# A change to a kernel

A Trainium2 kernel in Tile. Each change is traced through the code before it is run; then its result is given, and at the end why.

## The reference

~~~python
import math
import jax, jax.numpy as jnp
from jax import lax
import numpy as np
D_MODEL = 1024
BATCH = 1
SEQ = 256
DEPTH = 2
N_A = DEPTH // 2
N_B = DEPTH - N_A
CONV_W = 3
N_HEADS = 16
HEAD_DIM = D_MODEL // N_HEADS
ATT_DIM = N_HEADS * HEAD_DIM
MOBA_BLOCK = 256
MOBA_TOP_K = 3
Q_CHUNK = 128
N_BUCKETS = 32
MAX_EXACT = N_BUCKETS // 2
REL_MAX_DIST = 128
D_FF = 2816
FFN_CONV_W = 3
EPS = 1e-6
NEG = -1e30
kernel_name = "yoco_shortconv_moba_convglu"
def rms_norm(x, g):
    xf = x.astype(jnp.float32)
    y = xf * lax.rsqrt(jnp.mean(xf * xf, axis=-1, keepdims=True) + EPS)
    return (y * g.astype(jnp.float32)).astype(x.dtype)
def causal_dwconv(x, w):
    c = x.shape[-1]
    width = w.shape[0]
    return lax.conv_general_dilated(
        x, w[:, None, :].astype(x.dtype), window_strides=(1,),
        padding=[(width - 1, 0)], dimension_numbers=("NWC", "WIO", "NWC"),
        feature_group_count=c)
def short_conv_mixer(h, w_in, conv_w, w_out):
    b_gate, c_gate, hx = jnp.split(h @ w_in, 3, axis=-1)
    return (b_gate * causal_dwconv(c_gate * hx, conv_w)) @ w_out
def conv_glu_ffn(h, w_up, conv_w, conv_b, w_down):
    u = causal_dwconv(h @ w_up, conv_w) + conv_b
    g, v = jnp.split(u, 2, axis=-1)
    return (jax.nn.silu(g) * v) @ w_down
def rel_bucket(dist):
    n = jnp.maximum(dist, 0)
    is_small = n < MAX_EXACT
    nf = jnp.maximum(n, 1).astype(jnp.float32)
    large = MAX_EXACT + (jnp.log(nf / MAX_EXACT) / math.log(REL_MAX_DIST / MAX_EXACT)
                         * (N_BUCKETS - MAX_EXACT)).astype(jnp.int32)
    large = jnp.minimum(large, N_BUCKETS - 1)
    return jnp.where(is_small, n, large)
def shared_kv(x, kv_norm, w_k, w_v):
    h = rms_norm(x, kv_norm)
    bsz, s, _ = h.shape
    nbp = -(-s // MOBA_BLOCK)
    pad = nbp * MOBA_BLOCK - s
    k = (h @ w_k).reshape(bsz, s, N_HEADS, HEAD_DIM)
    v = (h @ w_v).reshape(bsz, s, N_HEADS, HEAD_DIM)
    k = jnp.pad(k, ((0, 0), (0, pad), (0, 0), (0, 0)))
    v = jnp.pad(v, ((0, 0), (0, pad), (0, 0), (0, 0)))
    k_blk = k.reshape(bsz, nbp, MOBA_BLOCK, N_HEADS, HEAD_DIM).transpose(0, 3, 1, 2, 4)
    v_blk = v.reshape(bsz, nbp, MOBA_BLOCK, N_HEADS, HEAD_DIM).transpose(0, 3, 1, 2, 4)
    count = jnp.clip(s - jnp.arange(nbp) * MOBA_BLOCK, 1, MOBA_BLOCK).astype(jnp.float32)
    k_mean = (k_blk.astype(jnp.float32).sum(axis=3) / count[:, None]).astype(k.dtype)
    return k_blk, v_blk, k_mean
def moba_attention(h, w_q, w_o, k_blk, v_blk, k_mean, rel_bias):
    bsz, s, _ = h.shape
    q = (h @ w_q).reshape(bsz, s, N_HEADS, HEAD_DIM).transpose(0, 2, 1, 3)
    nbp = k_blk.shape[2]
    k_sel = min(MOBA_TOP_K, nbp)
    n_chunks = s // Q_CHUNK
    scale = HEAD_DIM ** -0.5
    rb_t = rel_bias.T
    hi = jnp.arange(N_HEADS)
    own_slot = jnp.arange(k_sel + 1) == k_sel
    in_blk = jnp.arange(MOBA_BLOCK)
    def one_chunk(i):
        b = i // n_chunks
        q0 = (i % n_chunks) * Q_CHUNK
        qc = lax.dynamic_slice(q, (b, 0, q0, 0), (1, N_HEADS, Q_CHUNK, HEAD_DIM))[0]
        kb = lax.dynamic_index_in_dim(k_blk, b, 0, keepdims=False)
        vb = lax.dynamic_index_in_dim(v_blk, b, 0, keepdims=False)
        km = lax.dynamic_index_in_dim(k_mean, b, 0, keepdims=False)
        q_pos = q0 + jnp.arange(Q_CHUNK)
        own = q_pos // MOBA_BLOCK
        gate = jnp.einsum("hqd,hnd->hqn", qc, km).astype(jnp.float32)
        past = jnp.arange(nbp)[None, :] < own[:, None]
        gate = jnp.where(past[None], gate, NEG)
        _, top = lax.top_k(gate, k_sel)
        own_b = jnp.broadcast_to(own[None, :, None], (N_HEADS, Q_CHUNK, 1))
        idx = jnp.concatenate([top, own_b.astype(top.dtype)], axis=-1)
        kg = kb[hi[:, None, None], idx]
        vg = vb[hi[:, None, None], idx]
        sc = jnp.einsum("hqd,hqnkd->hqnk", qc, kg).astype(jnp.float32) * scale
        k_pos = idx[..., None] * MOBA_BLOCK + in_blk
        dist = q_pos[None, :, None, None] - k_pos
        sc = sc + rb_t[hi[:, None, None, None], rel_bucket(dist)].astype(jnp.float32)
        valid = jnp.where(own_slot[None, None, :, None], dist >= 0,
                          (idx < own[None, :, None])[..., None])
        sc = jnp.where(valid, sc, NEG)
        p = jax.nn.softmax(sc.reshape(N_HEADS, Q_CHUNK, -1), axis=-1).reshape(sc.shape)
        return jnp.einsum("hqnk,hqnkd->hqd", p.astype(vg.dtype), vg)
    o = lax.map(one_chunk, jnp.arange(bsz * n_chunks))
    o = o.reshape(bsz, n_chunks, N_HEADS, Q_CHUNK, HEAD_DIM).transpose(0, 1, 3, 2, 4)
    return o.reshape(bsz, s, ATT_DIM) @ w_o
def setup_inputs(seed: int = 0) -> dict:
    key = jax.random.key(seed)
    ks = jax.random.split(key, 20)
    f32 = jnp.float32
    nrm = lambda k, shape, sc: (jax.random.normal(k, shape, f32) * sc)
    gain = lambda k, shape: 1.0 + 0.05 * jax.random.normal(k, shape, f32)
    return {
        "x": jax.random.normal(ks[0], (BATCH, SEQ, D_MODEL), f32),
        "a_norm": gain(ks[1], (N_A, D_MODEL)),
        "a_w_in": nrm(ks[2], (N_A, D_MODEL, 3 * D_MODEL), D_MODEL ** -0.5),
        "a_conv": nrm(ks[3], (N_A, CONV_W, D_MODEL), CONV_W ** -0.5),
        "a_w_out": nrm(ks[4], (N_A, D_MODEL, D_MODEL), D_MODEL ** -0.5),
        "kv_norm": gain(ks[5], (D_MODEL,)),
        "w_k": nrm(ks[6], (D_MODEL, ATT_DIM), D_MODEL ** -0.5),
        "w_v": nrm(ks[7], (D_MODEL, ATT_DIM), D_MODEL ** -0.5),
        "b_norm": gain(ks[8], (N_B, D_MODEL)),
        "b_w_q": nrm(ks[9], (N_B, D_MODEL, ATT_DIM), D_MODEL ** -0.5),
        "b_w_o": nrm(ks[10], (N_B, ATT_DIM, D_MODEL), ATT_DIM ** -0.5),
        "rel_bias": nrm(ks[11], (N_BUCKETS, N_HEADS), 0.5),
        "f_norm": gain(ks[12], (DEPTH, D_MODEL)),
        "f_w_up": nrm(ks[13], (DEPTH, D_MODEL, 2 * D_FF), D_MODEL ** -0.5),
        "f_conv": nrm(ks[14], (DEPTH, FFN_CONV_W, 2 * D_FF), FFN_CONV_W ** -0.5),
        "f_conv_b": nrm(ks[15], (DEPTH, 2 * D_FF), 0.02),
        "f_w_down": nrm(ks[16], (DEPTH, D_FF, D_MODEL), D_FF ** -0.5),
        "final_norm": gain(ks[17], (D_MODEL,)),
    }
def reference(x, a_norm, a_w_in, a_conv, a_w_out, kv_norm, w_k, w_v, b_norm, b_w_q,
              b_w_o, rel_bias, f_norm, f_w_up, f_conv, f_conv_b, f_w_down, final_norm):
    k_blk = v_blk = k_mean = None
    for layer in range(DEPTH):
        if layer < N_A:
            i = layer
            x = x + short_conv_mixer(rms_norm(x, a_norm[i]), a_w_in[i], a_conv[i], a_w_out[i])
        else:
            if layer == N_A:
                k_blk, v_blk, k_mean = shared_kv(x, kv_norm, w_k, w_v)
            j = layer - N_A
            x = x + moba_attention(rms_norm(x, b_norm[j]), b_w_q[j], b_w_o[j],
                                   k_blk, v_blk, k_mean, rel_bias)
        x = x + conv_glu_ffn(rms_norm(x, f_norm[layer]), f_w_up[layer], f_conv[layer],
                             f_conv_b[layer], f_w_down[layer])
    return rms_norm(x, final_norm)
_drawn_inputs = setup_inputs
def setup_inputs(seed=0):
    import zlib
    import numpy as np
    out = dict(_drawn_inputs(seed))
    spreads = {}
    factors = {'kv_norm': 5.23, 'b_norm': 8.0, 'f_conv_b': 3.465}
    for name, (base, spread) in spreads.items():
        noise = np.random.default_rng([zlib.crc32(name.encode()), seed]).standard_normal(out[name].shape)
        drawn = base * np.exp(spread * noise) if base else spread * noise
        out[name] = __import__('jax').numpy.asarray(drawn.astype(out[name].dtype))
    for name, factor in factors.items():
        out[name] = (out[name] * factor).astype(out[name].dtype)
    return out
~~~

## The kernel

This version passes the check below.

~~~python
import math
from contextlib import ExitStack
import numpy as np
import concourse.bass as bass
import concourse.tile as tile
from concourse import mybir
from concourse._compat import with_exitstack
from concourse.masks import make_identity
F32 = mybir.dt.float32
F32R = mybir.dt.float32r
I32 = mybir.dt.int32
AF = mybir.ActivationFunctionType
OP = mybir.AluOpType
S = 256
D = 1024
KT = D // 128
NH = 16
FF = 2816
FJ = FF // 128
EPS = 1e-6
NEG = -1e30
N_BUCKETS = 32
MAX_EXACT = 16
REL_MAX_DIST = 128
BIG = 2 * KT * 128
SMALL = KT * 128
P_AN, P_KVN, P_BN, P_FN, P_FIN, P_CONV, P_FCW, P_FCB = 0, 8, 16, 24, 40, 48, 72, 336
P_ALL = 424
OUT_SHAPE = (S, D)
def f32(ap):
    return ap.bitcast(F32)
@with_exitstack
def yoco_kernel(ctx: ExitStack, tc: tile.TileContext, t: dict, out: bass.AP):
    nc = tc.nc
    V, A, G, PE = nc.vector, nc.scalar, nc.gpsimd, nc.tensor
    const = ctx.enter_context(tc.tile_pool(name="const", bufs=1))
    wpool = ctx.enter_context(tc.tile_pool(name="wpool", bufs=1))
    act = ctx.enter_context(tc.tile_pool(name="act", bufs=2))
    tmp = ctx.enter_context(tc.tile_pool(name="tmp", bufs=2))
    dram = ctx.enter_context(tc.tile_pool(name="dram", bufs=1, space=bass.MemoryType.DRAM))
    psum = ctx.enter_context(tc.tile_pool(name="psum", bufs=1, space=bass.MemoryType.PSUM))
    ctx.enter_context(tc.manual_schedule())
    RAW_BUFS = {"B": 3, "S": 3}
    by_tag = {"B": [], "S": []}
    ptr = {"B": [0, 0], "S": [0, 0]}
    class Unit:
        def __init__(self, src, n, slots=(0, 1, 2)):
            self.src, self.n, self.tag = src, n, "B" if n == BIG else "S"
            self.raw = self.hi = self.lo = None
            self.used = False
            mine = by_tag[self.tag]
            self.at = len(mine)
            last = {s: max([u.at for u in mine if u.slot == s], default=-1) for s in slots}
            self.slot = min(slots, key=lambda s: (last[s], s))
            self.prev = mine[last[self.slot]] if last[self.slot] >= 0 else None
            mine.append(self)
        def load(self, part=0, parts=1):
            if self.raw is None:
                self.raw = wpool.tile([128, self.n], F32, name="raw" + self.tag, bufs=RAW_BUFS[self.tag])
            c = slice(part * self.n // parts, (part + 1) * self.n // parts)
            nc.sync.dma_start(self.raw[:, c], self.src[:, c])
        def split_hi(self, part=0, parts=1):
            if self.hi is None:
                self.hi = wpool.tile([128, self.n], F32R, name=f"hi{self.tag}{self.slot}")
            c = slice(part * self.n // parts, (part + 1) * self.n // parts)
            A.activation(self.hi[:, c], self.raw[:, c], AF.Copy)
        def split_lo(self, part=0, parts=1):
            if self.lo is None:
                self.lo = wpool.tile([128, self.n], F32R, name=f"lo{self.tag}{self.slot}")
            c = slice(part * self.n // parts, (part + 1) * self.n // parts)
            V.tensor_sub(self.lo[:, c], self.raw[:, c], f32(self.hi[:, c]))
        def v(self, part, m):
            return part.rearrange("p (a m c) -> p a m c", m=m, c=self.n // (m * KT))
    def hi(tag, part=0, parts=1):
        n = ptr[tag][0]
        if n < len(by_tag[tag]) and (by_tag[tag][n].prev is None or by_tag[tag][n].prev.used):
            by_tag[tag][n].split_hi(part, parts)
            ptr[tag][0] += part == parts - 1
    def lo(tag, part=0, parts=1):
        n = ptr[tag][1]
        if n < len(by_tag[tag]) and by_tag[tag][n].hi is not None:
            by_tag[tag][n].split_lo(part, parts)
            if part == parts - 1:
                ptr[tag][1] += 1
                if n + RAW_BUFS[tag] < len(by_tag[tag]):
                    by_tag[tag][n + RAW_BUFS[tag]].load()
    MC = [Unit(t["w_mc"][j], BIG) for j in range(KT)]
    MB, MO = [], []
    for j in range(KT):
        MB.append(Unit(t["w_mb"][j], SMALL))
        if j >= 3:
            MO += [Unit(t["w_mo"][i], SMALL) for i in ((0, 1) if j == 3 else (j - 2,))]
    MO += [Unit(t["w_mo"][j], SMALL) for j in (KT - 2, KT - 1)]
    UP, DN = [None, None], [None, None]
    UP[0] = [Unit(t["w_up"][0, i], BIG) for i in range(FJ)]
    DN[0] = [Unit(t["w_dn"][0, i], SMALL) for i in range(FJ)]
    heads = [("v", 0), ("v", 1), ("v", 2)] + [("q", j) for j in range(KT)] + [("v", 3)]
    WH = {k: Unit(t["w_v" if k[0] == "v" else "w_qk"][k[1]], BIG, (0, 1)) for k in heads}
    WO = [Unit(t["w_o"][j], SMALL) for j in range(KT)]
    UP[1] = [Unit(t["w_up"][1, i], BIG, (0, 1) if i < 2 else (0, 1, 2)) for i in range(FJ)]
    DN[1] = [Unit(t["w_dn"][1, i], SMALL) for i in range(FJ)]
    ones = const.tile([128, 128], F32, name="ones")
    G.memset(ones, 1.0)
    warm = psum.tile([128, 512], F32, name="misc", bufs=1)
    for _ in range(10):
        PE.matmul(warm[:, :128], ones, ones, start=True, stop=True)
    first = const.tile([128, 1], F32, name="first")
    A.activation(first, ones[:, 0:1], AF.Copy)
    xT = act.tile([128, KT, S], F32, name="xres", bufs=1)
    pk = const.tile([128, P_ALL], F32, name="pk")
    nc.scalar.dma_start(pk[:, :P_FCW], t["pk"][:, :P_FCW])
    for q in range(4):
        nc.sync.dma_start(xT[:, 2 * q:2 * q + 2, :], t["xT"][:, 2 * q:2 * q + 2, :])
        MC[0].load(q, 4)
        MB[0].load(q, 4)
    for q in range(4):
        MC[1].load(q, 4)
    MB[1].load()
    MC[2].load()
    for u in by_tag["S"][2:RAW_BUFS["S"]]:
        u.load()
    nc.sync.dma_start(pk[:, P_FCW:], t["pk"][:, P_FCW:])
    rb = tmp.tile([33, NH], F32, name="rb", bufs=1)
    nc.sync.dma_start(rb, t["rb"])
    hot = tmp.tile([33, 384], F32, name="hot", tag="sc", bufs=3)
    nc.sync.dma_start(hot, t["hot"])
    ident = const.tile([128, 128], F32, name="ident")
    make_identity(nc, ident)
    def par(c, k=0):
        return pk[:, c + k:c + k + 1]
    def mm3(o, wh, wl, xh, xl, start, stop):
        PE.matmul(o, wh, xh, start=start, stop=False, skip_group_check=True)
        PE.matmul(o, wh, xl, start=False, stop=False, skip_group_check=True)
        PE.matmul(o, wl, xh, start=False, stop=stop, skip_group_check=True)
    def up_step(u, o, xh, xl, m, ks=range(KT)):
        assert u.lo is not None
        wh, wl = u.v(u.hi, m), u.v(u.lo, m)
        for k in ks:
            for i in range(m):
                mm3(o[:, i, :], wh[:, k, i, :], wl[:, k, i, :], xh[:, k, :], xl[:, k, :],
                    start=(k == 0 and i == 0), stop=(k == KT - 1))
        u.used = ks[-1] == KT - 1
    def down_bank(u, b, acc, hh, hl, first, last):
        for m in (2 * b, 2 * b + 1):
            mm3(acc[b][:, m % 2, :], u.hi[:, m * 128:(m + 1) * 128], u.lo[:, m * 128:(m + 1) * 128],
                hh, hl, start=(first and m % 2 == 0), stop=last)
    def token_bank(u, b, acc, hh, hl, first, last):
        tok, f = slice(b // 2 * 128, b // 2 * 128 + 128), slice(b % 2 * 512, b % 2 * 512 + 512)
        o = acc[b].rearrange("p a s -> p (a s)")
        PE.matmul(o, hh[:, tok], u.hi[:, f], start=first, stop=False, skip_group_check=True)
        PE.matmul(o, hh[:, tok], u.lo[:, f], start=False, stop=False, skip_group_check=True)
        PE.matmul(o, hl[:, tok], u.hi[:, f], start=False, stop=last, skip_group_check=True)
    def down_step(u, acc, h, first=False, bank=down_bank):
        assert u.lo is not None
        for b in range(4):
            bank(u, b, acc, *h, first, False)
        u.used = True
    def down_last(u2, acc, h2, bank=down_bank):
        for b in range(4):
            for n in range(2):
                assert u2[n].lo is not None
                bank(u2[n], b, acc, *h2[n], False, n == 1)
        for u in u2:
            u.used = True
    def acc_bank():
        return psum.tile([128, 2, S], F32, name="acc", bufs=4)
    def up_bank():
        return psum.tile([128, 2, S], F32, name="up", bufs=3)
    def rev(a):
        return a[..., ::-1]
    def same(a):
        return a
    def parts_tiles():
        return (act.tile([128, KT, S], F32R, name="xh", tag="xh"), act.tile([128, KT, S], F32R, name="xl", tag="xl"))
    def scaled_hi(x, gain, ks, xh, order=same):
        for k in ks:
            A.activation(xh[:, k, :], order(x[:, k, :]), AF.Identity, scale=par(gain, k))
    def scaled_lo(x, gain, ks, xh, xl, order=same):
        for k in ks:
            V.scalar_tensor_tensor(xl[:, k, :], order(x[:, k, :]), par(gain, k), f32(xh[:, k, :]),
                                   op0=OP.mult, op1=OP.subtract)
    def squares(x, sq, q):
        A.activation(sq[:, 2 * q:2 * q + 2, :], x[:, 2 * q:2 * q + 2, :], AF.Square)
    def sum_squares(sq, half, order=same):
        f = 4 * half
        V.tensor_add(sq[:, f:f + 2, :], sq[:, f:f + 2, :], sq[:, f + 2:f + 4, :])
        if half:
            V.tensor_add(sq[:, 0:2, :], sq[:, 0:2, :], sq[:, 4:6, :])
            V.tensor_add(sq[:, 2, :], order(sq[:, 0, :]), order(sq[:, 1, :]))
    def square_tile():
        return act.tile([128, KT, S], F32, name="sq", tag="oh", bufs=1)
    def boundary(acc, x, gain, order=same):
        xh, xl = parts_tiles()
        sq = square_tile()
        for q in range(5):
            if q < 4:
                V.tensor_add(x[:, 2 * q:2 * q + 2, :], acc[q], x[:, 2 * q:2 * q + 2, :])
                scaled_hi(x, gain, (2 * q, 2 * q + 1), xh, order)
            if q:
                scaled_lo(x, gain, (2 * q - 2, 2 * q - 1), xh, xl, order)
                squares(x, sq, q - 1)
        sum_squares(sq, 0)
        for part in range(2):
            lo("B", part, 2)
        sum_squares(sq, 1, order)
        return xh, xl, sq
    def rsqrt(ms, y, a, eng=V):
        eng.tensor_scalar(y.bitcast(I32), ms.bitcast(I32), -0.5, float(0x5F3759DF), op0=OP.mult, op1=OP.add)
        for _ in range(3):
            eng.tensor_mul(a, y, y)
            if eng is V:
                V.scalar_tensor_tensor(a, a, -0.5, ms, op0=OP.mult, op1=OP.mult)
                V.scalar_tensor_tensor(y, a, 1.5, y, op0=OP.add, op1=OP.mult)
            else:
                eng.tensor_mul(a, a, ms)
                eng.tensor_scalar(a, a, -0.5, 1.5, op0=OP.mult, op1=OP.add)
                eng.tensor_mul(y, a, y)
    def rstd_cols(sq):
        ps = psum.tile([128, 512], F32, name="misc", bufs=1)
        for c in range(2):
            PE.matmul(ps[:, c:c + 1], sq[:, 2, c * 128:(c + 1) * 128], ones[:, 0:1],
                      start=(c == 0), stop=True, skip_group_check=True)
        w = tmp.tile([128, 8], F32, name="nw")
        ms, y, a = w[:, 0:2], w[:, 2:4], w[:, 4:6]
        V.tensor_scalar(ms, ps[:, 0:2], 1.0 / D, EPS, op0=OP.mult, op1=OP.add)
        rsqrt(ms, y, a)
        dg = tmp.tile([128, 2, 128], F32, name="dg", tag="bias")
        for c in range(2):
            V.tensor_scalar(dg[:, c, :], ident, y[:, c:c + 1], None, op0=OP.mult)
        return y, dg
    def rstd_rows(dg, scales=(1.0,), orders=(same,)):
        ps = psum.tile([128, 512], F32, name="misc", bufs=1)
        PE.matmul(ps[:, :S], ones, dg.rearrange("p c s -> p (c s)"), start=True, stop=True)
        r = act.tile([128, 2, S], F32, name="rr", bufs=1)
        for n, s in enumerate(scales):
            A.activation(r[:, n, :], orders[n](ps[:, :S]), AF.Copy, scale=s)
        return r
    ext_d = dram.tile([NH, 384], F32, name="ext_d")
    def bias_table():
        ps = psum.tile([128, 512], F32, name="misc", bufs=1)
        PE.matmul(ps[:NH, :384], rb, hot, start=True, stop=True)
        e = tmp.tile([NH, 384], F32, name="ext", tag="pr", bufs=4)
        A.activation(e, ps[:NH, :384], AF.Copy)
        nc.scalar.dma_start(ext_d, e)
    def bias_pair(j):
        b = tmp.tile([128, 2, S], F32, name="bias", tag="bias")
        nc.sync.dma_start(b, bass.AP(tensor=ext_d.tensor, offset=ext_d.offset + 2 * j * 384,
                                     ap=[[1, 128], [384, 2], [1, S]]))
        return b
    def split_act(src, tag, shape, bufs):
        h = tmp.tile(shape, F32R, name="sh", tag=tag + "h", bufs=bufs)
        lw = tmp.tile(shape, F32R, name="sl", tag=tag + "l", bufs=bufs)
        return (h, lw), lambda: A.activation(h, src, AF.Copy), lambda: V.tensor_sub(lw, src, f32(h))
    def tap(o, u, w, back):
        V.scalar_tensor_tensor(o[:, back:], u[:, :S - back], w, o[:, back:], op0=OP.mult, op1=OP.add)
    mc, mb, z = {}, {}, {}
    xh, xl = parts_tiles()
    mc[0], mb[0] = up_bank(), acc_bank()
    for q in range(4):
        scaled_hi(xT, P_AN, (2 * q, 2 * q + 1), xh)
        scaled_lo(xT, P_AN, (2 * q, 2 * q + 1), xh, xl)
        hi("B", q, 4)
        lo("B", q, 4)
        hi("S", q, 4)
        lo("S", q, 4)
        up_step(MC[0], mc[0], xh, xl, 2, (2 * q, 2 * q + 1))
        up_step(MB[0], mb[0], xh, xl, 1, (2 * q, 2 * q + 1))
    sq = square_tile()
    for q in range(4):
        hi("B", q, 4)
        squares(xT, sq, q)
        lo("B", q, 4)
        if q == 2:
            sum_squares(sq, 0)
    sum_squares(sq, 1)
    hi("S")
    lo("S")
    rr = None
    def mixer_a(j, fill=None):
        w = [par(P_CONV, 3 * j + n) for n in range(3)]
        m = tmp.tile([128, 2, S], F32, name="u", bufs=2)
        V.tensor_mul(m[:, 1, :], mc[j][:, 0, :], rr[:, 1, :])
        V.tensor_mul(m[:, 0, :], mc[j][:, 1, :], m[:, 1, :])
        o = tmp.tile([128, 2, S], F32, name="cv", bufs=2)
        A.activation(o[:, 0, :], m[:, 0, :], AF.Identity, scale=w[2])
        hi("B")
        if fill:
            lo(fill)
        tap(o[:, 0, :], m[:, 0, :], w[1], 1)
        tap(o[:, 0, :], m[:, 0, :], w[0], 2)
        V.tensor_mul(o[:, 1, :], o[:, 0, :], rr[:, 0, :])
        return o[:, 1, :]
    def mixer_b(j, o, fill=None):
        hid = tmp.tile([128, S], F32, name="hid", tag="pr", bufs=4)
        V.tensor_mul(hid, mb[j][:, 0, :], o)
        z[j], zh, zl = split_act(hid, "z", [128, S], 4)
        zh()
        if fill:
            lo(fill)
        zl()
    mc[1] = acc_bank()
    up_step(MC[1], mc[1], xh, xl, 2, range(0, 6))
    _, dg = rstd_cols(sq)
    for q in range(4):
        hi("B", q, 4)
        lo("B", q, 4)
    hi("S")
    hi("B")
    up_step(MC[1], mc[1], xh, xl, 2, range(6, 8))
    mb[1] = acc_bank()
    up_step(MB[1], mb[1], xh, xl, 1)
    mc[2] = up_bank()
    up_step(MC[2], mc[2], xh, xl, 2, range(0, 2))
    rr = rstd_rows(dg)
    A.activation(rr[:, 1, :], rr[:, 0, :], AF.Square)
    lo("S")
    up_step(MC[2], mc[2], xh, xl, 2, range(2, 8))
    mb[2] = psum.tile([128, 512], F32, name="misc", bufs=1).rearrange("p (a s) -> p a s", s=S)
    up_step(MB[2], mb[2], xh, xl, 1)
    for i in range(2):
        o = mixer_a(i, "B")
        hi("S")
        mixer_b(i, o, "S")
    hi("S")
    mc[3] = up_bank()
    up_step(MC[3], mc[3], xh, xl, 2)
    mixer_b(2, mixer_a(2, "S"))
    mb[3] = up_bank()
    up_step(MB[3], mb[3], xh, xl, 1)
    o = mixer_a(3, "B")
    hi("S")
    mixer_b(3, o, "S")
    acc = [acc_bank() for _ in range(4)]
    for i in range(2):
        down_step(MO[i], acc, z[i], first=(i == 0))
        hi("S")
        lo("S")
    bias_table()
    for j in range(4, KT):
        mc[j] = up_bank()
        up_step(MC[j], mc[j], xh, xl, 2)
        o = mixer_a(j, "S")
        mb[j] = up_bank()
        up_step(MB[j], mb[j], xh, xl, 1)
        hi("S")
        mixer_b(j, o, "B" if j < KT - 1 else "S")
        if j < KT - 1:
            lo("S")
        if j == KT - 3:
            lo("B")
        down_step(MO[j - 2], acc, z[j - 2])
        hi("S")
        if j == KT - 1:
            lo("S")
    down_last(MO[KT - 2:], acc, [z[KT - 2], z[KT - 1]])
    xh, xl, sq = boundary(acc, xT, P_FN)
    hi("S")
    LAG = 3
    def ffn(layer, xh, xl, sq, bank=down_bank, between=None):
        ub, hd, low = {}, {}, {}
        up, dn = UP[layer], DN[layer]
        def conv(j, last=False):
            c0 = 2 * FJ * layer + j
            cw = [[par(P_FCW, 3 * (c0 + half * FJ) + n) for n in range(3)] for half in range(2)]
            u = tmp.tile([128, 2, S], F32, name="u", bufs=2)
            V.tensor_mul(u, ub[j], rr[:, 0:1, :].to_broadcast([128, 2, S]))
            if j:
                low[j - 1]()
            if not last:
                lo("B")
            o = tmp.tile([128, 2, S], F32, name="cv", bufs=2)
            for half in range(2):
                A.activation(o[:, half, :], u[:, half, :], AF.Identity, scale=cw[half][2],
                             bias=par(P_FCB, c0 + half * FJ))
            hi("B")
            for back in (1, 2):
                for half in range(2):
                    tap(o[:, half, :], u[:, half, :], cw[half][2 - back], back)
            return o
        def gate(j, o, last=False):
            sl = tmp.tile([128, S], F32, name="sl", tag="sc", bufs=3)
            hi("S")
            A.activation(sl, o[:, 0, :], AF.Silu)
            lo("S", 0, 1 + last)
            hid = tmp.tile([128, S], F32, name="hid", tag="pr", bufs=4)
            V.tensor_mul(hid, sl, o[:, 1, :])
            hd[j], zh, low[j] = split_act(hid, "z", [128, S], 4)
            zh()
            if last:
                lo("S", 1, 2)
                low[j]()
        acc = None
        for i in range(FJ):
            ub[i] = up_bank()
            if i == 1:
                up_step(up[1], ub[1], xh, xl, 2, range(0, 4))
                _, dg = rstd_cols(sq)
                lo("S")
                A.activation(first, ones[:, 0:1], AF.Silu)
                up_step(up[1], ub[1], xh, xl, 2, range(4, 8))
                rr = rstd_rows(dg)
                gate(0, conv(0))
            else:
                up_step(up[i], ub[i], xh, xl, 2)
            last = i == FJ - 1
            if i:
                o = conv(i, last)
                if not last:
                    gate(i, o)
            if i == 0 and between:
                between()
            if i >= LAG:
                if i == LAG:
                    acc = [acc_bank() for _ in range(4)]
                down_step(dn[i - LAG], acc, hd[i - LAG], first=(i == LAG), bank=bank)
            if last:
                gate(i, o, True)
            elif i == FJ - 2:
                hi("S")
                lo("S")
            if i == 0:
                hi("B")
        down_step(dn[FJ - 3], acc, hd[FJ - 3], bank=bank)
        down_last(dn[FJ - 2:], acc, [hd[FJ - 2], hd[FJ - 1]], bank)
        return acc
    acc = ffn(0, xh, xl, sq)
    xvh, xvl, sq = boundary(acc, xT, P_KVN, rev)
    xqh, xql = parts_tiles()
    vh = wpool.tile([128, 2, D], F32R, name="vh", tag="hiB2")
    vl = wpool.tile([128, 2, D], F32R, name="vl", tag="loB2")
    oh = None
    ol = act.tile([128, KT, S], F32R, name="ol", tag="ol", bufs=1)
    vb, qb, qs, sb, pr, pt, ps_, ob, bias = {}, {}, {}, {}, {}, {}, {}, {}, {}
    ycol = rr = None
    def v_step(n, ks=range(KT)):
        u = WH["v", n]
        assert u.lo is not None
        wh, wl = u.v(u.hi, 1), u.v(u.lo, 1)
        for k in ks:
            for c in range(2):
                tok = slice(c * 128, (c + 1) * 128)
                o = vb[n][:, c, :]
                PE.matmul(o, xvh[:, k, tok], wh[:, k, 0, :], start=(k == 0 and c == 0), stop=False,
                          skip_group_check=True)
                PE.matmul(o, xvh[:, k, tok], wl[:, k, 0, :], start=False, stop=False, skip_group_check=True)
                PE.matmul(o, xvl[:, k, tok], wh[:, k, 0, :], start=False, stop=(k == KT - 1),
                          skip_group_check=True)
        u.used = ks[-1] == KT - 1
    def v_out(n):
        cols = slice(n * 256, (n + 1) * 256)
        for c in range(2):
            A.activation(vh[:, c, cols], vb[n][:, c, :], AF.Identity, scale=ycol[:, c:c + 1])
        for c in range(2):
            V.scalar_tensor_tensor(vl[:, c, cols], vb[n][:, c, :], ycol[:, c:c + 1], f32(vh[:, c, cols]),
                                   op0=OP.mult, op1=OP.subtract)
    def qk_step(j, ks=range(KT)):
        u = WH["q", j]
        assert u.lo is not None
        wh, wl = u.v(u.hi, 2), u.v(u.lo, 2)
        for k in ks:
            mm3(qb[j][:, 0, :], wh[:, k, 0, :], wl[:, k, 0, :], xqh[:, k, :], xql[:, k, :],
                start=(k == 0), stop=(k == KT - 1))
            mm3(qb[j][:, 1, :], wh[:, k, 1, :], wl[:, k, 1, :], xvh[:, k, :], xvl[:, k, :],
                start=False, stop=(k == KT - 1))
        u.used = ks[-1] == KT - 1
    def qk_out(j):
        q = tmp.tile([128, 2, S], F32, name="u", bufs=2)
        V.tensor_mul(q, qb[j], rr)
        h = tmp.tile([128, 2, S], F32R, name="qh", tag="cv", bufs=2)
        lw = tmp.tile([128, 2, S], F32R, name="ql", tag="ql", bufs=2)
        A.activation(h, q, AF.Copy)
        qs[j] = h, lw
        return lambda: V.tensor_sub(lw, q, f32(h))
    def scores(j, bank):
        h, lw = qs[j]
        for e in range(2):
            sb[j, e] = bank()
            b = sb[j, e].rearrange("p a s -> p (a s)")
            d = slice(e * 64, (e + 1) * 64)
            for c, o in ((1, b[:, 0:256]), (0, b[:, 256:384])):
                tok, ks = slice(c * 128, (c + 1) * 128), slice(128 - c * 128, S)
                PE.matmul(o, h[d, 0, tok], h[d, 1, ks], start=(c == 1), stop=False, skip_group_check=True)
                PE.matmul(o, h[d, 0, tok], lw[d, 1, ks], start=False, stop=False, skip_group_check=True)
                PE.matmul(o, lw[d, 0, tok], h[d, 1, ks], start=False, stop=True, skip_group_check=True)
    CHUNKS = ((0, slice(0, 256), slice(0, 256)), (1, slice(256, 384), slice(0, 128)))
    def softmax(j):
        sc, st = {}, {}
        for e in range(2):
            b = sb[j, e].rearrange("p a s -> p (a s)")
            sc[e] = tmp.tile([128, 384], F32, name="sc", tag="sc", bufs=3)
            st[e] = tmp.tile([128, 8], F32, name="st", bufs=4)
            for n, cols, bc in CHUNKS:
                V.tensor_tensor_reduce(sc[e][:, cols], b[:, cols], bias[j][:, e, bc], 1.0, 3.0e38,
                                       OP.add, OP.min, st[e][:, n:n + 1])
        for e in range(2):
            pr[j, e] = tmp.tile([128, 384], F32, name="pr", tag="pr", bufs=4)
            for n, cols, _ in CHUNKS:
                A.activation(pr[j, e][:, cols], sc[e][:, cols], AF.Exp, scale=-1.0, bias=st[e][:, n:n + 1],
                             accum_out=st[e][:, 2 + n:3 + n])
        def finish():
            for e in range(2):
                for n, cols, _ in CHUNKS:
                    A.activation(pr[j, e][:, cols], pr[j, e][:, cols], AF.Identity, scale=st[e][:, 4 + n:5 + n])
        return finish, lambda: [V.reciprocal(st[e][:, 4:6], st[e][:, 2:4]) for e in range(2)]
    def transposes(j, bank):
        for e in range(2):
            pt[j, e] = bank()
            b = pt[j, e].rearrange("p a s -> p (a s)")
            p = pr[j, e]
            PE.transpose(b[:, 0:128], p[:, 256:384], ident)
            PE.transpose(b[:, 128:256], p[:, 128:256], ident)
            PE.transpose(b[:, 256:384], p[:, 0:128], ident)
    def pt_out(j):
        low = []
        for e in range(2):
            b = pt[j, e].rearrange("p a s -> p (a s)")[:, 0:384]
            ps_[j, e], make_hi, make_lo = split_act(b, "z", [128, 384], 4)
            make_hi()
            low.append(make_lo)
        return lambda: [f() for f in low]
    def pv(j, bank):
        b = ob[j] = bank()
        f = slice(j * 128, (j + 1) * 128)
        for e in range(2):
            h, lw = ps_[j, e]
            mm3(b[:, e, :], vh[:, 1, f], vl[:, 1, f], h[:, 0:256], lw[:, 0:256], start=(e == 0), stop=False)
            mm3(b[:, e, 128:256], vh[:, 0, f], vl[:, 0, f], h[:, 256:384], lw[:, 256:384], start=False, stop=True)
    def o_out(j):
        for e in range(2):
            d = slice(e * 64, (e + 1) * 64)
            A.activation(oh[d, j, :], ob[j][d, e, :], AF.Copy)
        for e in range(2):
            d = slice(e * 64, (e + 1) * 64)
            V.tensor_sub(ol[d, j, :], ob[j][d, e, :], f32(oh[d, j, :]))
    class Held:
        used = False
    next(u for u in UP[1] if u.slot == 2).prev = Held
    low_q, low_p, fin = {}, {}, {}
    def attend(i, qk=True, s=True, tr=True, v=True, banks=(acc_bank, acc_bank, up_bank)):
        if tr and 0 <= i - 2 < KT:
            transposes(i - 2, banks[0])
        if s and 0 <= i - 1 < KT:
            scores(i - 1, banks[1])
        if v and 0 <= i - 3 < KT:
            pv(i - 3, banks[2])
        if qk:
            hi("B")
        if qk and i < KT:
            low_q[i] = qk_out(i)
        if tr and 0 <= i - 2 < KT:
            low_p[i - 2] = pt_out(i - 2)
        if s and 0 <= i - 1 < KT:
            fin[i - 1], inverse = softmax(i - 1)
        if qk:
            lo("B")
        if s and 0 <= i - 1 < KT:
            inverse()
        if tr and 0 <= i - 2 < KT:
            low_p[i - 2]()
        if qk and i < KT:
            low_q[i]()
        if v and 0 <= i - 3 < KT:
            o_out(i - 3)
        if s and 0 <= i - 1 < KT:
            fin[i - 1]()
    for kind, n in heads:
        if kind == "v":
            vb[n] = acc_bank() if n < 3 else up_bank()
            if n == 1:
                v_step(1, range(0, 4))
                ycol, dg = rstd_cols(sq)
                v_step(1, range(4, 8))
                oh = act.tile([128, KT, S], F32R, name="oh", tag="oh", bufs=1)
            elif n == 2:
                v_step(2, range(0, 2))
                rr = rstd_rows(dg, (-0.125, 1.0), (rev, same))
                v_step(2, range(2, 8))
                bias[0] = bias_pair(0)
            else:
                v_step(n)
            if n == 0:
                scaled_hi(xT, P_BN, range(0, 6), xqh)
                hi("B")
                scaled_hi(xT, P_BN, range(6, 8), xqh)
                lo("B")
            elif n == 1:
                scaled_lo(xT, P_BN, range(0, 4), xqh, xql)
                hi("B")
                lo("B")
                scaled_lo(xT, P_BN, range(4, 8), xqh, xql)
                v_out(0)
            elif n == 2:
                hi("B")
                lo("B")
                v_out(1)
                v_out(2)
                A.activation(first, ones[:, 0:1], AF.Exp)
            else:
                v_out(3)
        else:
            qb[n] = up_bank()
            qk_step(n)
            attend(n)
            if n + 1 < KT:
                bias[n + 1] = bias_pair(n + 1)
            if 3 <= n < 6:
                hi("S")
                lo("S")
    attend(KT, banks=(up_bank, acc_bank, up_bank))
    def wo(j):
        down_step(WO[j], acc, (oh[:, j, :], ol[:, j, :]), first=(j == 0))
        if j < 5:
            hi("S")
            lo("S")
    acc = [acc_bank() for _ in range(4)]
    wo(0)
    wo(1)
    attend(KT + 1, banks=(up_bank, None, up_bank))
    hi("B")
    lo("B")
    wo(2)
    wo(3)
    attend(KT + 2, banks=(None, None, up_bank))
    Held.used = True
    wo(4)
    wo(5)
    down_last(WO[KT - 2:], acc, [(oh[:, j, :], ol[:, j, :]) for j in (KT - 2, KT - 1)])
    xh, xl, sq = boundary(acc, xT, P_FN + KT)
    hi("B")
    lo("B")
    hi("S")
    xt = act.tile([128, 4, 512], F32, name="xt", tag="ol", bufs=1)
    gb = act.tile([128, D], F32, name="gb", tag="xl")
    y = act.tile([128, 4, 512], F32, name="y", tag="xh")
    nc.sync.dma_start(gb, t["gf"].to_broadcast([128, D]))
    def turn():
        for b in range(4):
            ps = acc_bank().rearrange("p a s -> p (a s)")
            for m in range(4):
                k = b % 2 * 4 + m
                PE.transpose(ps[:, m * 128:(m + 1) * 128], xT[:, k, b // 2 * 128:b // 2 * 128 + 128], ident)
            A.activation(xt[:, b, :], ps, AF.Copy)
    acc = ffn(1, xh, xl, sq, token_bank, turn)
    w = tmp.tile([128, 12], F32, name="nl", bufs=1)
    sums, r, a = w[:, 0:4], w[:, 4:6], w[:, 6:8]
    def gain(b):
        return gb[:, b % 2 * 512:b % 2 * 512 + 512]
    def total(b):
        V.tensor_add(xt[:, b, :], acc[b].rearrange("p a s -> p (a s)"), xt[:, b, :])
        A.activation(tmp.tile([128, 512], F32, name="junk", tag="u"), xt[:, b, :], AF.Square,
                     accum_out=sums[:, b % 2 * 2 + b // 2:b % 2 * 2 + b // 2 + 1])
    def gained(b):
        V.tensor_mul(y[:, b, :], xt[:, b, :], gain(b))
    def norm(c, eng):
        ms = sums[:, c:c + 1]
        if eng is V:
            V.tensor_scalar(ms, ms, 1.0 / D, EPS, op0=OP.mult, op1=OP.add)
            V.scalar_tensor_tensor(ms, sums[:, 2 + c:3 + c], 1.0 / D, ms, op0=OP.mult, op1=OP.add)
        else:
            eng.tensor_add(ms, ms, sums[:, 2 + c:3 + c])
            eng.tensor_scalar(ms, ms, 1.0 / D, EPS, op0=OP.mult, op1=OP.add)
        rsqrt(ms, r[:, c:c + 1], a[:, c:c + 1], eng)
    def give(b):
        nc.sync.dma_start(out[b // 2 * 128:b // 2 * 128 + 128, b % 2 * 512:b % 2 * 512 + 512], y[:, b, :])
    total(0)
    total(1)
    norm(0, G)
    gained(0)
    gained(1)
    total(2)
    total(3)
    gained(2)
    for b in (0, 1):
        A.activation(y[:, b, :], y[:, b, :], AF.Identity, scale=r[:, 0:1])
        give(b)
    norm(1, V)
    V.scalar_tensor_tensor(y[:, 3, :], xt[:, 3, :], r[:, 1:2], gain(3), op0=OP.mult, op1=OP.mult)
    give(3)
    A.activation(y[:, 2, :], y[:, 2, :], AF.Identity, scale=r[:, 1:2])
    give(2)
def _buckets():
    n = np.arange(S)
    large = MAX_EXACT + (np.log(np.maximum(n, 1).astype(np.float32) / np.float32(MAX_EXACT))
                         / np.float32(math.log(REL_MAX_DIST / MAX_EXACT))
                         * np.float32(N_BUCKETS - MAX_EXACT)).astype(np.int32)
    return np.where(n < MAX_EXACT, n, np.minimum(large, N_BUCKETS - 1))
def _hot():
    b = _buckets()
    h = np.zeros((33, 384), np.float32)
    for i in range(384):
        d = min(i - 127, S - 1)
        h[b[d] if d >= 0 else 32, i] = -1.0
    return h
def _lay_out(i):
    a = {k: np.asarray(v) for k, v in i.items()}
    c = np.ascontiguousarray
    kpc = lambda w: w.reshape(KT, 128, -1)
    cols = lambda v: v.reshape(-1, 128).T
    r = {}
    r["xT"] = c(a["x"][0].T.reshape(KT, 128, S).transpose(1, 0, 2))
    win = kpc(a["a_w_in"][0]).reshape(KT, 128, 3, KT, 128)
    r["w_mc"] = c(win[:, :, 1:3].transpose(3, 1, 0, 2, 4)).reshape(KT, 128, BIG)
    r["w_mb"] = c(win[:, :, 0].transpose(2, 1, 0, 3)).reshape(KT, 128, SMALL)
    r["w_mo"] = c(a["a_w_out"][0].reshape(KT, 128, D))
    up = a["f_w_up"].reshape(2, KT, 128, 2, FJ, 128)
    r["w_up"] = c(up.transpose(0, 4, 2, 1, 3, 5)).reshape(2, FJ, 128, BIG)
    r["w_dn"] = c(a["f_w_down"].reshape(2, FJ, 128, D))
    r["w_v"] = c(kpc(a["w_v"]).reshape(KT, 128, 4, 256).transpose(2, 1, 0, 3)).reshape(4, 128, BIG)
    qk = np.stack([kpc(a["b_w_q"][0]).reshape(KT, 128, KT, 128), kpc(a["w_k"]).reshape(KT, 128, KT, 128)], 3)
    r["w_qk"] = c(qk.transpose(2, 1, 0, 3, 4)).reshape(KT, 128, BIG)
    r["w_o"] = c(a["b_w_o"][0].reshape(KT, 128, D))
    r["pk"] = c(np.concatenate([
        cols(a["a_norm"][0]), cols(a["kv_norm"]), cols(a["b_norm"][0]),
        cols(a["f_norm"].reshape(-1)), cols(a["final_norm"]),
        a["a_conv"][0].reshape(3, KT, 128).transpose(2, 1, 0).reshape(128, -1),
        a["f_conv"].reshape(2, 3, 2 * FJ, 128).transpose(3, 0, 2, 1).reshape(128, -1),
        a["f_conv_b"].reshape(4 * FJ, 128).T], 1))
    r["gf"] = c(a["final_norm"].reshape(1, D))
    r["rb"] = c(np.concatenate([a["rel_bias"], np.full((1, NH), NEG, np.float32)], 0))
    r["hot"] = _hot()
    return r
def kernel(**inputs):
    import concourse.bacc as _bacc
    from concourse.bass_utils import run_bass_kernel_spmd as _run
    arrays = _lay_out(inputs)
    nc = _bacc.Bacc("TRN2", target_bir_lowering=False, num_devices=1)
    t = {n: nc.dram_tensor(n, v.shape, mybir.dt.from_np(v.dtype), kind="ExternalInput").ap()
         for n, v in arrays.items()}
    out = nc.dram_tensor("out", OUT_SHAPE, F32, kind="ExternalOutput").ap()
    with tile.TileContext(nc) as tc:
        yoco_kernel(tc, t, out)
    r = _run(nc, [arrays], core_ids=[0])
    return np.asarray(r.results[0]["out"]).reshape(1, S, D)
~~~

## The check

Each version is built for the chip and then run in the instruction-level simulator with its race detector on. The run must end, and the outputs must be finite and agree with the reference within bounds. A version can fail by a data race, a semaphore race, a deadlock, NaN or inf, wrong values, a read of memory that it has not written, or a refusal by the build. The simulator fills memory that was never written with NaN and refuses most reads of bytes that still belong to an earlier tile. Tile gives a tile its slot at its first write; tiles of one tag take their slots in the order in which the code first writes them, while other ready work may be reordered; a deadlock over slots is found when the kernel is built.

## Change 1, to the kernel above

~~~diff
--- before.py
+++ after.py
@@ -393,11 +393,11 @@
         for i in range(FJ):
             ub[i] = up_bank()
             if i == 1:
-                up_step(up[1], ub[1], xh, xl, 2, range(0, 4))
+                up_step(up[1], ub[1], xh, xl, 2, range(0, 3))
                 _, dg = rstd_cols(sq)
                 lo("S")
                 A.activation(first, ones[:, 0:1], AF.Silu)
-                up_step(up[1], ub[1], xh, xl, 2, range(4, 8))
+                up_step(up[1], ub[1], xh, xl, 2, range(3, 8))
                 rr = rstd_rows(dg)
                 gate(0, conv(0))
             else:
@@ -567,7 +567,7 @@
         if kind == "v":
             vb[n] = acc_bank() if n < 3 else up_bank()
             if n == 1:
-                v_step(1, range(0, 4))
+                v_step(1, range(0, 3))
                 ycol, dg = rstd_cols(sq)
                 v_step(1, range(4, 8))
                 oh = act.tile([128, KT, S], F32R, name="oh", tag="oh", bufs=1)
~~~

### Trace

1. The hunks, in order.
 - Hunk 1, in `ffn`, trip `i == 1`: the first `up_step` now covers `range(0, 3)` and the second `range(3, 8)`. It touches bank `ub[1]` (tag `up`), the unit `up[1]`, and the place of `rstd_cols(sq)` in the TensorE stream.
 - Hunk 2, in the `heads` loop, `n == 1`: the first `v_step` now covers `range(0, 3)`; the second stays `range(4, 8)`. It touches bank `vb[1]` (tag `acc`), the unit `WH["v", 1]`, and the place of `rstd_cols(sq)`.
 - No tile, tag, shape or semaphore is added.

2. Hunk 1, coverage. `for k in ks:` runs k = 0, 1, 2 in the first call and k = 3, 4, 5, 6, 7 in the second. All eight K-tiles are visited once, in the old order. `start=(k == 0 and i == 0)` fires once, at k = 0; `stop=(k == KT - 1)` fires at k = 7. `u.used = ks[-1] == KT - 1` gives 2 == 7, False, then 7 == 7, True. Indexing a range with -1 is valid.

3. Hunk 1, interleaving. Does the earlier `rstd_cols` disturb the open group in `ub[1]`? It writes `ps[:, c:c + 1]` in a tile of tag `misc`, while `ub[1]` has tag `up`. Two live PSUM tiles have different banks, so the `start=(c == 0)` clear in the misc bank does not touch the bits of `ub[1]`; the Trainium skill's PSUM page confines that clear to the bank holding the output. The reads of `sq[:, 2, ...]` follow `sum_squares(sq, 1, order)` in `boundary`, already issued, and Tile adds the wait.

4. Hunk 1, slots and cycles. `rstd_cols` first writes `misc`, whose previous tile was last read long before: in layer 0 by `bias_table`'s activation, in layer 1 by `rstd_rows` of the attention. Its VectorE work depends on `sq` and that matmul, and neither depends on k = 3. `lo("S")` and the later `up_step` keep their order. The `up` tag has three buffers, and `ub[0]` and `ub[1]` are the live ones here. This hunk changes only when TensorE turns to the norm.

5. Hunk 2, coverage by hand. In `v_step(1, range(0, 3))` k = 0, 1, 2. Then `v_step(1, range(4, 8))` gives k = 4, 5, 6, 7. Is k = 3 done elsewhere for `n == 1`? The only other calls are `v_step(2, range(0, 2))`, `v_step(2, range(2, 8))` and `v_step(n)` in the `else`, reached with n = 0 or 3. Nothing adds `xvh[:, 3, tok]` times `wh[:, 3, 0, :]` to `vb[1]`. The three products of that K-tile, for both c, are missing.

6. Hunk 2, structure. Could the gap raise an error before values matter? `start=(k == 0 and c == 0)` clears the bank; c = 1 at k = 0 finds its columns clear and overwrites. `stop=(k == KT - 1)` still comes at k = 7, and every column of `vb[1]` was written at k = 0, so no unwritten PSUM is read. `u.used` is False after 2 == 7 and True after k = 7, as `split_hi` of a later unit in that slot requires. `xvh[:, 3, :]` and the weights are still written; being unread at one place blocks no slot release, since other accessors (`v_step(0)`, `qk_step`) read the activations and the weight tile is one tile per unit.

7. Hunk 2, consequence. `v_out(1)` reads `vb[1][:, c, :]` into `vh[:, c, 256:512]` and `vl` likewise, scaled by `ycol`. So V for features 256 to 511, heads 4 to 7, lacks 128 of its 1024 contraction terms. Terms of similar size mean about 1/8 of the variance is gone, an error near sqrt(1/8), roughly 35 percent of each value in those heads. `kv_norm` is scaled by 5.23, so V is large, near 5 per element.

8. Does this reach the output? `pv(j)` uses `f = slice(j * 128, (j + 1) * 128)`, so j = 2 and 3 read the damaged columns. `o_out` puts them in `oh[:, 2:4, :]`, and `wo(2)` and `wo(3)` add them into every output feature. The residual, second FFN and final norm carry it on. Early tokens attend to few keys, so V is hardly averaged and the error in the attention output is of order one there, against residual values of a few units. Nothing later recomputes V. All values stay finite: the softmax does not use V, and the final norm divides by a positive mean plus `EPS`.

9. Weighing. Hunk 1 is a complete repartition of eight K-tiles and closes on `range(3, 8)`. Hunk 2 leaves k = 3 out of the V projection for columns 256 to 511, certain on every schedule, with no build rule, wait or slot broken. The forecast is a run that ends cleanly with finite outputs outside the bounds: wrong values.

Verdict before the run: it gives wrong values (chance of passing: 2 in 100).

### Result

The version gave wrong values.

~~~text
output 0 (1, 256, 1024): relative error 1.711e-01 (under 2e-2 is asked for); farthest at (0, 91, 236): 1.844725251197815 for 0.9888191223144531
~~~

## Trying a fix

Step 5 found this fault: `v_step(1, range(0, 3))` is followed by `v_step(1, range(4, 8))`, so K-tile 3 never enters `vb[1]`. The relative error 1.711e-01 against 2e-2 fits the damage followed in steps 7 and 8. The second range has to start at 3, which keeps the earlier `rstd_cols(sq)`.

~~~diff
--- before.py
+++ after.py
@@ -570,5 +570,5 @@
                 v_step(1, range(0, 3))
                 ycol, dg = rstd_cols(sq)
-                v_step(1, range(4, 8))
+                v_step(1, range(3, 8))
                 oh = act.tile([128, KT, S], F32R, name="oh", tag="oh", bufs=1)
             elif n == 2:
~~~

With `range(3, 8)` the two calls cover k = 0 to 7 once each in ascending order, with one start at k = 0 and the stop at k = 7, so `vb[1]` holds the full sum. The norm still comes one K-tile earlier, in the `misc` bank. No tile, slot or count changes, and the first hunk already has this form. The remaining risk is a second fault hidden by the wrong values, which looks small. Chance of passing: 97 in 100.

The patched version passed the check.

The run confirms that starting the second range at 3 cures the fault; the version was not run on a chip. The patch adds no order and gives up nothing of the change: `rstd_cols(sq)` still comes one K-tile earlier in both places. Ending the first range at 4 would also mend the sum, at the price of that earlier place in the `heads` loop. Both hunks passed together.

## Why change 1 failed

The rule comes from the code: `v_step` adds only the K-tiles in its `ks`, so the ranges given for one bank must together cover all `KT` = 8 once each. Before the change, `range(0, 4)` and `range(4, 8)` met at 4, which protected the sum. A chip would be harmed too, since the 6 matmuls for k = 3 are not in the program (chip not run).

The trace in hindsight. The forecast was right. Step 5 decided it by listing the `v_step` calls and finding none that runs k = 3 for `n == 1`; steps 7 and 8 follow the columns correctly to `wo(2)` and `wo(3)`.

Step 6 is false in one detail: "as `split_hi` of a later unit in that slot requires". `split_hi` tests only whether its own `self.hi` is None; the function `hi` tests `prev.used` before calling it. The conclusion stands.

The 35 percent in step 7 is an estimate for V in those heads, which the result does not measure. The ranges of the first hunk, 0 to 2 and 3 to 7, do cover all eight, and the patched version keeps them and passes, in line with steps 2 to 4.

To carry over. When a change moves the point at which an accumulation loop is split, list the indices of both ranges and check that each K-tile appears exactly once; correct start, stop and `used` flags do not show that the middle is complete.
